# A change to a kernel

A Trainium2 kernel in raw Bass for eight cores. Each change is traced through the code before it is run; then its result is given, and at the end why.

## The inputs

From the reference program:

~~~python
D_MODEL = 1024
BATCH = 16
SEQ = 256
DEPTH = 1
DEC_BATCH = 4
DEC_SEQ = 4096
PAST_LEN = 512
GRID_W = 64
N_ATT_HEADS = 8
DIFF_HEAD_DIM = 64
V_HEAD_DIM = 2 * DIFF_HEAD_DIM
QK_WIDTH = N_ATT_HEADS * 2 * DIFF_HEAD_DIM
D_ATT = N_ATT_HEADS * V_HEAD_DIM
D_LRU = 1024
N_LRU_BLOCKS = 8
LRU_BLOCK = D_LRU // N_LRU_BLOCKS
CONV_WIDTH = 4
LRU_C = 8.0
D_MIX = D_ATT + D_LRU
SPLITS = (QK_WIDTH, 2 * QK_WIDTH, 2 * QK_WIDTH + D_ATT, 2 * QK_WIDTH + 2 * D_ATT, 2 * QK_WIDTH + 2 * D_ATT + D_LRU)
D_IN_TOTAL = 2 * QK_WIDTH + 2 * D_ATT + 2 * D_LRU
ROPE_BASE = 10000.0
Q_BLOCK = 128
EPS = 1e-6
def setup_inputs(seed: int = 0) -> dict:
    key = jax.random.key(seed)
    ks = jax.random.split(key, 32)
    f32 = jnp.float32
    nrm = lambda k, s, sc: jax.random.normal(k, s, f32) * sc
    a0 = jax.random.uniform(ks[20], (DEPTH, 2, D_LRU), f32, 0.9, 0.999)
    s0 = a0 ** (1.0 / LRU_C)
    return {
        "x_prompt": nrm(ks[0], (BATCH, SEQ, D_MODEL), 1.0),
        "x_sample": nrm(ks[1], (DEC_BATCH, DEC_SEQ, D_MODEL), 1.0),
        "cache_k": nrm(ks[2], (DEC_BATCH, DEPTH, PAST_LEN, N_ATT_HEADS, 2 * DIFF_HEAD_DIM), 1.0),
        "cache_v": nrm(ks[3], (DEC_BATCH, DEPTH, PAST_LEN, N_ATT_HEADS, V_HEAD_DIM), 1.0),
        "state_lru": nrm(ks[4], (DEC_BATCH, DEPTH, 2, D_LRU), 0.5),
        "c": nrm(ks[5], (DEC_BATCH, D_MODEL), 1.0),
        "c_ctx": nrm(ks[6], (D_MODEL,), 1.0),
        "w_ada": nrm(ks[7], (DEPTH, D_MODEL, 3 * D_MODEL), 0.5 * D_MODEL ** -0.5),
        "b_ada": nrm(ks[8], (DEPTH, 3 * D_MODEL), 0.02),
        "g_pre": 1.0 + nrm(ks[9], (DEPTH, D_MODEL), 0.02),
        "w_in": nrm(ks[10], (DEPTH, D_MODEL, D_IN_TOTAL), D_MODEL ** -0.5),
        "lambda_q1": nrm(ks[11], (DEPTH, DIFF_HEAD_DIM), 0.1),
        "lambda_k1": nrm(ks[12], (DEPTH, DIFF_HEAD_DIM), 0.1),
        "lambda_q2": nrm(ks[13], (DEPTH, DIFF_HEAD_DIM), 0.1),
        "lambda_k2": nrm(ks[14], (DEPTH, DIFF_HEAD_DIM), 0.1),
        "g_subln": 1.0 + nrm(ks[15], (DEPTH, V_HEAD_DIM), 0.02),
        "conv_w": nrm(ks[16], (DEPTH, CONV_WIDTH, D_LRU), CONV_WIDTH ** -0.5),
        "conv_b": nrm(ks[17], (DEPTH, D_LRU), 0.02),
        "w_rgate": nrm(ks[18], (DEPTH, 2, N_LRU_BLOCKS, LRU_BLOCK, LRU_BLOCK), LRU_BLOCK ** -0.5),
        "b_rgate": nrm(ks[19], (DEPTH, 2, D_LRU), 0.02),
        "w_igate": nrm(ks[21], (DEPTH, 2, N_LRU_BLOCKS, LRU_BLOCK, LRU_BLOCK), LRU_BLOCK ** -0.5),
        "b_igate": nrm(ks[22], (DEPTH, 2, D_LRU), 0.02),
        "lru_lambda": jnp.log(s0) - jnp.log1p(-s0),
        "w_out": nrm(ks[23], (DEPTH, D_MIX, D_MODEL), D_MIX ** -0.5),
        "g_post": 1.0 + nrm(ks[24], (DEPTH, D_MODEL), 0.02),
    }
~~~

## The kernel

This version passes the check below. Parts that the changes do not touch are left out, as marked.

~~~python
import contextlib
import numpy as np
import concourse.bass as bass
import concourse.mybir as mybir
from concourse.bass_utils import run_bass_kernel_spmd
F32 = mybir.dt.float32
BF16 = mybir.dt.bfloat16
AF = mybir.ActivationFunctionType
ALU = mybir.AluOpType
AX = mybir.AxisListType
NCORES = 8
T_S = 4096
# ... lines 13 to 18 stand in the diff
NJ = 8
NU = 146
NJOB = 10
# ... lines 22 to 38 left out
COST = {"K": 1.75, "Q": 1.75, "X": 1.75, "LG": 1.75, "PK": 1.75, "PQ": 1.75, "V": 1.85, "G": 1.85, "PT": 1.8, "C": 1.1,
# ... lines 40 to 44 left out
LRU_AT = [("X", 7, 0), ("X", 6, 3), ("C", 7, 6), ("X", 5, 8), ("C", 6, 11), ("R", 0, 12), ("I", 0, 13), ("X", 4, 15), ("C", 5, 17),
          ("R", 1, 18), ("I", 1, 19), ("R", 2, 21), ("I", 2, 22), ("X", 3, 24), ("C", 4, 27), ("X", 2, 30), ("C", 3, 33),
          ("R", 3, 38), ("I", 3, 39), ("R", 4, 41), ("I", 4, 42), ("X", 1, 44), ("C", 2, 47), ("R", 5, 49), ("I", 5, 50),
          ("X", 0, 52), ("C", 1, 55), ("C", 0, 58), ("R", 6, 64), ("I", 6, 65), ("R", 7, 67), ("I", 7, 68), ("R", 8, 70), ("I", 8, 71),
          ("X", 8, 74), ("LG", 0, 79), ("R", 9, 85), ("I", 9, 86), ("R", 10, 88), ("I", 10, 89), ("R", 11, 91), ("I", 11, 92),
          ("C", 8, 94), ("LG", 1, 98), ("R", 12, 106), ("I", 12, 107), ("R", 13, 109), ("I", 13, 110), ("LG", 2, 103),
          ("LG", 3, 114), ("LG", 4, 122)]
def plan_fill():
# ... lines 53 to 75 left out
    for i in range(20):
        for hc in range(2):
            at = 38 + 3.375 * (2 * i + hc) if i < 16 else NU + 8 + i
            want.append((LAST + at, len(want), "O", i, hc))
# ... lines 80 to 104 left out
def plan_steps():
# ... lines 106 to 117 left out
    for k, (kind, h, n) in enumerate(FILL):
# ... lines 119 to 172 left out
        if kind == "X" and n == 8 and h + 1 < NJ:
            put("POOL", s + 1, "load_wx", h + 1, 0)
        if kind == "LG" and n == 4 and h + 1 < NJ:
            put("POOL", s + 1, "load_wl", h + 1, 0)
        if kind == "I" and n == 13 and h + 1 < NJ:
            put("POOL", s + 1, "load_wt", h + 1, 0)
        if kind == "G" and n == 4 and h + 1 < NH:
            put("POOL", s + 1, "load_wg", h + 1, 0)
        if kind == "CK" and h + 1 < NH:
            put("POOL", s + 1, "load_ck", h + 1, 0)
    for h in range(NH):
        for b in range(5):
            e = pair_end(h, b) + (5 if b == 0 else 1)
            put("DVE", e + 1, "squares", h, b)
            put("POOL", e + 1, "rstd", h, b)
            put("DVE", e + 4, "apply", h, b)
    for h in range(1, NH):
        done = max(slot_of(*f) for f in FILL if f[1] == h - 1 and f[0] in ("Q", "K", "V", "PK", "PQ", "PT"))
        put("POOL", done + 1, "load_wq", h, 0)
        put("POOL", NU * (h - 1) + 131, "load_cv", h, 0)
# ... lines 193 to 197 left out
assert min(slot_of("G", NH - 1, b) for b in range(5)) > WO_SLOT
def bcast_last(ap2, n):
    return bass.AP(ap2.tensor, ap2.offset, list(ap2.ap) + [[0, n]])
# ... lines 201 to 203 left out
def build_program():
    nc = bass.Bass("TRN2", target_bir_lowering=False)
    def din(name, shape, dt=F32):
        return nc.dram_tensor(name, list(shape), dt, kind="ExternalInput").ap()
    def dout(name, shape):
        return nc.dram_tensor(name, list(shape), F32, kind="ExternalOutput").ap()
    xs = din("xs", [T_S, 1024])
    xp = din("xp", [T_P, 1024])
    ck = din("ck", [512, 1024])
# ... lines 213 to 222 stand in the diff
    rope_d = din("rope", [8, 128, 2, 512])
    w_x = din("w_x", [8, 1024, 128])
    w_gl = din("w_gl", [8, 1024, 128])
    w_gate = din("w_gate", [128, 8 * 4 * 128])
    lru_vec = din("lru_vec", [128, 8 * 14])
    w_out = din("w_out", [2048, 1024])
    lam_v = din("lam_v", [128, 256])
    gsub_r = din("gsub_r", [128, 128])
# ... lines 231 to 237 left out
    place = [(nc.sbuf_base + 31) // 32 * 32]
    def sb(name, free, dt):
        n = int(np.prod(free))
        nb = (n * (4 if dt == F32 else 2) + 31) // 32 * 32
        assert place[0] + nb <= nc.sbuf_usable_end, (name, place[0], nb)
        ap = nc.alloc_sbuf_tensor_at(name, [128, n], dt, offset=place[0]).ap()
        place[0] += nb
        if len(free) == 2:
            ap = ap.rearrange("p (a b) -> p a b", a=free[0])
        elif len(free) == 3:
            ap = ap.rearrange("p (a b c) -> p a b c", a=free[0], b=free[1])
        return ap
    ident = sb("ident", [128], BF16)
    pmat = sb("pmat_t", [128], BF16)
    modAB = sb("modAB", [16, 2], F32)
    nlam = sb("nlam", [2], F32)
    gs = sb("gs", [128], F32)
    lvec = sb("lvec", [8, 14], F32)
    lcon = sb("lcon", [8, 8], F32)
    st_out = sb("st_out", [8, 4], F32)
    small = sb("small", [64], F32)
    zero_c = sb("zero_c", [1], F32)
    nhalf = sb("nhalf", [4], F32)
    ht_place = place[0]
    hT = sb("hT", [8, T_S + T_P], BF16)
    after_hT = place[0]
    wq = sb("wq", [8, 384], BF16)
    wga = sb("wga", [8, 128], BF16)
    wx = sb("wx", [8, 128], BF16)
    wgl = sb("wgl", [8, 128], BF16)
# ... lines 268 to 275 stand in the diff
    vp = sb("vp", [4, 130], BF16)
    shared = place[0]
    gatt = [sb("gatt%d" % i, [4, 128], F32) for i in range(2)]
# ... lines 279 to 293 left out
    lru_place = place[0]
# ... lines 295 to 303 left out
    sg = sb("sg", [512], F32)
    lru_b = sb("lru_b", [512], BF16)
    after_lru = place[0]
# ... lines 307 to 326 stand in the diff
    mix7 = [sb("mix7_%d" % i, [512], BF16) for i in range(2)]
    junk = sb("junk", [512], BF16)
    ss_e = sb("ss_e", [20, 2], F32)
    vr_e = sb("vr_e", [20], F32)
    rs_e = sb("rs_e", [20], F32)
    assert place[0] <= after_lru
    place[0] = ht_place
# ... lines 334 to 337 left out
    assert place[0] <= after_hT
# ... lines 339 to 341 left out
    def bank(i):
        return PS[:, i, :] if i < 4 else (PV[:, i - 4, :] if i < 6 else PF[:, i - 6, :])
    def bank_bf(i):
        return bank(i).bitcast(BF16)
# ... lines 346 to 365 left out
    wqkv_v = [w_qkv[h].rearrange("(kc p) n -> p kc n", p=128) for h in range(NH)]
    wga_v = [w_ga[h].rearrange("(kc p) n -> p kc n", p=128) for h in range(NH)]
    wada_v = w_ada.rearrange("(kc p) n -> p kc n", p=128)
    wx_v = [w_x[j].rearrange("(kc p) n -> p kc n", p=128) for j in range(NJ)]
    wgl_v = [w_gl[j].rearrange("(kc p) n -> p kc n", p=128) for j in range(NJ)]
# ... lines 371 to 376 left out
    with contextlib.ExitStack() as st:
        def sem(name):
            return st.enter_context(nc.semaphore(name))
# ... lines 380 to 400 stand in the diff
        s_a_hT = sem("a_hT")
        s_pe_fill = sem("pe_fill")
        s_evac = [sem("evac%d" % i) for i in range(2)]
# ... lines 404 to 411 left out
        s_p_ones = sem("p_ones")
# ... lines 413 to 462 left out
        def gate_of(h, b):
            return gat7[b] if h == NH - 1 else gatt[(5 * h + b) % 2]
        def read_out(e, kind, h, n):
# ... lines 466 to 480 stand in the diff
                    read_out(e, SWAP[kind], h, n)
# ... lines 482 to 488 stand in the diff
            def mix_store(h, b):
                t0 = T_OWN if b == 0 else (b - 1) * 512
                read_out(e, "MT", h, b)
# ... lines 492 to 551 left out
        def pool_program(e):
            e.memset(ident, 0.0).then_inc(s_p_ident, 1)
            e.wait_ge(s_p_ident, 1)
            e.affine_select(out=ident, in_=ident, pattern=[[-1, 128]], compare_op=ALU.not_equal, fill=1.0, base=0,
                            channel_multiplier=1).then_inc(s_p_ident, 1)
            e.memset(zero_c, 0.0).then_inc(s_p_ones, 1)
            e.memset(nhalf, -0.5).then_inc(s_p_ones, 1)
            e.memset(vh[:, :, 128:130], 1.0).then_inc(s_p_ones, 1)
            e.memset(vp[:, :, 128:130], 1.0).then_inc(s_p_ones, 1)
            def load_wq(h):
                if h > 0:
                    e.wait_ge(s_pe_fill, max(FIDX[f] for f in FILL if f[1] == h - 1 and f[0] in ("Q", "K", "V", "PK", "PQ", "PT")) + 1)
                e.dma_start(out=wq, in_=wqkv_v[h], max_dma_last_dim=4096).then_inc(s_d_wq, 16)
            def load_wga(h):
                if h > 0:
                    written(e, "G", h - 1, 4)
                e.dma_start(out=wga, in_=wga_v[h], max_dma_last_dim=4096).then_inc(s_d_wga, 16)
            def load_wx(j):
                if j > 0:
                    written(e, "X", j - 1, 8)
                e.dma_start(out=wx, in_=wx_v[j], max_dma_last_dim=4096).then_inc(s_d_wx, 16)
            def load_wgl(j):
                if j > 0:
                    written(e, "LG", j - 1, 4)
                e.dma_start(out=wgl, in_=wgl_v[j], max_dma_last_dim=4096).then_inc(s_d_wgl, 16)
            def load_wt(j):
                if j > 0:
                    written(e, "I", j - 1, 13)
                e.dma_start(out=wt.rearrange("p a b -> p (a b)"), in_=w_gate[:, j * 512:(j + 1) * 512], max_dma_last_dim=4096).then_inc(s_d_wt, 16)
            def load_ck(h):
                if h > 0:
                    written(e, "CK", h - 1, 0)
                e.dma_start(out=ckb, in_=ck_v[:, :, h * 128:(h + 1) * 128], max_dma_last_dim=4096).then_inc(s_d_ck, 16)
            def load_cv(h):
# ... lines 586 to 604 stand in the diff
                r = RIDX[SWAP[kind], h, g]
                read_out(e, kind, h, g)
                if h > 0:
# ... lines 608 to 612 left out
                e.tensor_tensor(dst, rt1, rt2, ALU.add).then_inc(s_p_rope, 1)
            def gate_scale(h, b):
# ... lines 615 to 617 left out
                e.tensor_tensor(ga, ga, bcast_mid(gs, 4), ALU.mult).then_inc(s_p_gg, 1)
            def sub_rstd(h, b):
# ... lines 620 to 623 left out
                e.tensor_scalar(vr_j, ss_j, 1.0 / 128, EPS, ALU.mult, ALU.add).then_inc(s_p_vr, 1)
# ... lines 625 to 627 left out
                e.tensor_tensor(rs_j, vr_j, nhalf, ALU.pow).then_inc(s_p_rs, 1)
# ... lines 629 to 637 left out
            def gate_square(j, s):
# ... lines 639 to 642 left out
                e.tensor_tensor(Mset[k % NSET], Aset[k % NSET], Aset[k % NSET], ALU.mult).then_inc(s_p_M, 1)
            def load_wO():
                e.wait_ge(s_v_lo, 5 * NJ)
                e.wait_ge(s_d_lo, 16 * 5 * NJ)
                for c4 in range(4):
                    e.dma_start(out=wO[:, c4 * 4:(c4 + 1) * 4, :], in_=wout_v[:, c4 * 4:(c4 + 1) * 4, :],
                                max_dma_last_dim=4096).then_inc(s_d_wO, 16)
            def out_rstd(i):
                e.wait_ge(s_a_so, 2 * i + 2)
                e.tensor_tensor(vr_e[:, i:i + 1], ss_e[:, i, 0:1], ss_e[:, i, 1:2], ALU.add).then_inc(s_p_ve, 1)
                e.wait_ge(s_p_ve, 2 * i + 1)
                e.tensor_scalar(vr_e[:, i:i + 1], vr_e[:, i:i + 1], 1.0 / 1024, EPS, ALU.mult, ALU.add).then_inc(s_p_ve, 1)
                e.wait_ge(s_p_ve, 2 * i + 2)
                e.tensor_tensor(rs_e[:, i:i + 1], vr_e[:, i:i + 1], nhalf[:, 0:1], ALU.pow).then_inc(s_p_ro, 1)
            def out_add(i):
                e.wait_ge(s_v_yt, i + 1)
                e.wait_ge(s_d_xr[i % 4], 16 * (i // 4 + 1))
                e.tensor_tensor(yt[i % 4], yt[i % 4], xr[i % 4], ALU.add).then_inc(s_p_yt, 1)
            def add_states(j, n):
                c = G_ORDER[n]
                if c == 8:
                    e.wait_ge(s_v_st, 4 * (j + 1))
                    e.tensor_tensor(hf[0], hf[0], hf[1], ALU.add).then_inc(s_p_hs, 1)
# ... lines 666 to 672 stand in the diff
                        rope_add(n[0], h, n[1])
                    elif step == "ub":
                        chunk_bf16(h, n)
# ... lines 676 to 681 left out
                    elif step == "rstd":
                        sub_rstd(h, n)
                    elif step == "load_wq":
                        load_wq(h)
                    elif step == "load_wg":
                        load_wga(h)
                    elif step == "load_wx":
                        load_wx(h)
                    elif step == "load_wl":
                        load_wgl(h)
                    elif step == "load_wt":
                        load_wt(h)
                    elif step == "load_ck":
                        load_ck(h)
                    elif step == "load_cv":
                        load_cv(h)
# ... lines 698 to 700 left out
                        out_rstd(h)
                    elif step == "out_add":
                        out_add(h)
# ... lines 704 to 748 stand in the diff
                p, job, t, nt = unit(u)
                if U >= 2:
                    e.wait_ge(s_a_E, U - 1)
# ... lines 752 to 760 left out
                for kk in range(2):
                    for m in range(2):
                        x = mm(bank(2 * (U % 2) + m)[:, kk * 256:(kk + 1) * 256], kt_ap(job, 2 * t + kk)[m * 64:(m + 1) * 64, :],
                               q_ap(job)[m * 64:(m + 1) * 64, :], True, True)
                x.then_inc(s_pe_S, 1)
            def values(U):
# ... lines 767 to 769 left out
                if U == 0:
                    e.wait_ge(s_p_ones, 4)
# ... lines 772 to 779 left out
                for kk in range(2):
                    for m in range(2):
                        for qs in range(2):
                            x = mm(region(2 * m + qs), Et[U % 3][:, m, kk * 256 + qs * 128:kk * 256 + (qs + 1) * 128], v_ap(job, 2 * t + kk),
# ... lines 784 to 788 left out
            def project(k, w, c):
                for kc in range(8):
                    x = mm(fbank(k), w[:, kc, :], hT[:, kc, hcols(c)], kc == 0, kc == 7)
                x.then_inc(s_pe_fill, 1)
            def project_tiles(k, w, cols, n):
                for ii, c in enumerate(cols):
                    for kc in range(8):
                        x = mm(fbank(k)[:, ii * n:(ii + 1) * n], hT[:, kc, c], w[:, kc, :], kc == 0 and ii == 0, kc == 7, True)
                x.then_inc(s_pe_fill, 1)
            def rope_swap(k, kind, h, g):
                read_out(e, SWAP[kind], h, g)
                mm(fbank(k), pmat, qb, True, True).then_inc(s_pe_fill, 1)
            def cache_k(k, h):
                e.wait_ge(s_d_ck, 16 * (h + 1))
                for t in range(4):
                    x = e.transpose(out=fbank(k).bitcast(BF16)[:, t * 128:(t + 1) * 128], in_=ckb[:, t, :], identity=ident)
                x.then_inc(s_pe_fill, 1)
            def mix_transposes(k, h, b):
                e.wait_ge(s_v_att, 5 * h + b + 1)
                for ii in range(4):
                    x = e.transpose(out=fbank(k).bitcast(BF16)[:, ii * 128:(ii + 1) * 128], in_=att_b[:, ii, :], identity=ident)
# ... lines 810 to 822 left out
            def lru_gate(k, j, s, which):
                c, d = DC[s]
                e.wait_ge(s_p_ub, 9 * j + C_ORDER.index(c) + 1)
                mm(fbank(k), wt[:, 2 * d + which, :], ub[uslot(c)], True, True).then_inc(s_pe_fill, 1)
            def project_out(k, i, hc):
# ... lines 828 to 831 left out
                for c in range(15):
                    mm(fbank(k), mt[b % 2][:, c, cols], wO[:, c if c < 7 else c + 1, hc * 512:(hc + 1) * 512], c == 0, False)
                read_out(e, "MT", NH - 1, b)
                mm(fbank(k), mix7[b % 2][:, cols], wO[:, 7, hc * 512:(hc + 1) * 512], False, True).then_inc(s_pe_fill, 1)
            def fill(k):
# ... lines 837 to 856 left out
                elif kind == "X":
# ... lines 858 to 871 left out
            e.wait_ge(s_d_pmat, 16)
# ... lines 873 to 878 left out
                while k < NF and FILL_SLOT[k] == U:
                    fill(k)
                    k += 1
# ... lines 882 to 902 stand in the diff
                e.wait_ge(s_v_mod, 3)
                e.wait_ge(s_pe_tr, 4 * g + 4)
                for kc in (2, 3):
                    x = act(hT[:, kc, g * 512:(g + 1) * 512], bank_bf(pb + 1)[:, (kc % 2) * 512:(kc % 2) * 512 + 512], AF.Identity,
                            modAB[:, 8 + kc, j:j + 1], modAB[:, kc, j:j + 1])
                x.then_inc(s_a_hT, 1)
# ... lines 909 to 915 stand in the diff
                if U >= 3:
                    e.wait_ge(s_pe_AV, U - 2)
                b = 2 * (U % 2)
                act(Et[U % 3].rearrange("p a b -> p (a b)"), PS[:, b:b + 2, :].rearrange("p a b -> p (a b)"), AF.Exp, 0.125).then_inc(s_a_E, 1)
# ... lines 920 to 927 left out
            def lru_r(j, s):
# ... lines 929 to 934 left out
                act(Aset[k % NSET], fbank(f), AF.Tanh, 0.5, lcon[:, j, d:d + 1]).then_inc(s_evac[f % 2], 1)
            def lru_i(j, s):
# ... lines 937 to 940 left out
                act(Iset[k % NSET], fbank(f), AF.Tanh, 0.5, lcon[:, j, 2 + d:3 + d]).then_inc(s_evac[f % 2], 1)
                read_out(e, "R", j, s)
                act(Aset[k % NSET], Aset[k % NSET], AF.Exp, lcon[:, j, 4 + d:5 + d], lcon[:, j, 4 + d:5 + d]).then_inc(s_a_ex, 1)
            def roots(j, q):
                for s in BATCHES[q]:
                    k = NDC * j + s
                    e.wait_ge(s_p_M, k + 1)
                    act(Mset[k % NSET], Mset[k % NSET], AF.Sqrt, -1.0, 1.0).then_inc(s_a_sq, 1)
# ... lines 949 to 952 left out
            def out_squares(i, hc):
                written(e, "O", i, hc)
                if 2 * i + hc > 0:
                    e.wait_ge(s_a_so, 2 * i + hc)
                e.activation(out=junk, in_=fbank(FIDX["O", i, hc]), func=AF.Square, scale=1.0, bias=0.0,
                             accum_out=ss_e[:, i, hc:hc + 1]).then_inc(s_a_so, 1)
# ... lines 959 to 973 left out
                        out_squares(h, n)
        def vector_program(e):
            e.wait_ge(s_a_cs, 1)
# ... lines 977 to 1001 stand in the diff
                e.wait_ge(s_pe_tr, 4 * g + 4)
                for kc in (0, 1, 4, 5, 6, 7):
# ... lines 1004 to 1028 stand in the diff
                written(e, kind, h, g)
                if r > 0:
                    pk, ph, pg = ROPES[r - 1]
# ... lines 1032 to 1035 left out
                e.tensor_tensor(rt1, fbank(k), tab[r % 2][:, 0, :], ALU.mult).then_inc(s_evac[k % 2], 1)
            def rope_second(kind, h, g):
                k, r = FIDX[kind, h, g], RIDX[SWAP[kind], h, g]
                written(e, kind, h, g)
                e.tensor_tensor(rt2, fbank(k), tab[r % 2][:, 1, :], ALU.mult).then_inc(s_evac[k % 2], 1)
# ... lines 1041 to 1070 left out
            def gate(h, b):
# ... lines 1072 to 1075 left out
                e.scalar_tensor_tensor(ga, ga, 1.0, fbank(k), ALU.add, ALU.mult).then_inc(s_evac[k % 2], 1)
# ... lines 1077 to 1082 left out
            def finish_job(h, p):
# ... lines 1084 to 1091 left out
                e.reciprocal(rden, a_[:, :, 128]).then_inc(s_v_rd, 1)
                e.wait_ge(s_v_rd, n + 1)
                e.tensor_scalar(rden[:, 2:4], rden[:, 2:4], nlam[:, 0:1], None, ALU.mult).then_inc(s_v_rd2, 1)
                for qs in range(2):
                    e.tensor_scalar(a_[:, qs, 0:128], a_[:, qs, 0:128], rden[:, qs:qs + 1], None, ALU.mult).then_inc(s_v_o1, 1)
                e.wait_ge(s_v_rd2, n + 1)
                for qs in range(2):
                    e.wait_ge(s_v_o1, 2 * n + qs + 1)
                    e.scalar_tensor_tensor(o_j[:, 2 * (p % 2) + qs, :], a_[:, 2 + qs, 0:128], rden[:, 2 + qs:3 + qs], a_[:, qs, 0:128],
                                           ALU.mult, ALU.add).then_inc(s_v_o, 1)
            def sub_squares(h, b):
# ... lines 1103 to 1106 left out
                e.tensor_tensor(osq, o_j, o_j, ALU.mult).then_inc(s_v_osq, 1)
# ... lines 1108 to 1110 left out
                e.tensor_reduce(ss_j, osq, AX.X, ALU.add).then_inc(s_v_ss, 1)
# ... lines 1112 to 1147 left out
            def take_conv(j, c):
# ... lines 1149 to 1156 left out
                e.tensor_scalar(uf[uslot(c)], fbank(k), lvec[:, j, 5:6], None, ALU.add).then_inc(s_evac[k % 2], 1)
            def gated_input(j, s):
# ... lines 1159 to 1161 left out
                e.scalar_tensor_tensor(Iset[k % NSET], Iset[k % NSET], 1.0, uf[uslot(c)], ALU.add, ALU.mult).then_inc(s_v_iu, 1)
            def scan(j, s):
# ... lines 1164 to 1168 left out
                e.tensor_tensor(I_, I_, Mset[k % NSET], ALU.mult).then_inc(s_v_im, 1)
# ... lines 1170 to 1183 left out
                elif d == 0:
# ... lines 1185 to 1187 left out
                    e.tensor_tensor_scan(hf[c % 2], A_, I_, init, ALU.mult, ALU.add).then_inc(s_v_sc, 1)
                else:
                    init = lcon[:, j, 7:8] if c == 7 else hb[(c + 1) % 4][:, 0:1]
                    e.tensor_tensor_scan(hb[c % 4][:, ::-1], A_[:, ::-1], I_[:, ::-1], init, ALU.mult, ALU.add).then_inc(s_v_sc, 1)
            def prompt_states(j):
                e.wait_ge(s_v_sc, NDC * j + 14)
                for q in range(2):
                    e.tensor_scalar(st_out[:, j, 2 * q:2 * q + 1], hf[0][:, q * 256 + 255:q * 256 + 256], 0.5, None, ALU.mult).then_inc(s_v_st, 1)
                    e.tensor_scalar(st_out[:, j, 2 * q + 1:2 * q + 2], hf[1][:, q * 256:q * 256 + 1], 0.5, None, ALU.mult).then_inc(s_v_st, 1)
            def gate_path(j, n):
                k = FIDX["LG", j, n]
                e.wait_ge(s_a_gg, 5 * j + n + 1)
                e.scalar_tensor_tensor(sg, sg, 1.0, fbank(k), ALU.add, ALU.mult).then_inc(s_evac[k % 2], 1)
            def lru_out(j, n):
# ... lines 1202 to 1207 left out
                e.scalar_tensor_tensor(lru_b, hf[0] if c == 8 else hb[c], 0.25, sg, ALU.mult, ALU.mult).then_inc(s_v_lo, 1)
            def take_out(i, hc):
                k = FIDX["O", i, hc]
                e.wait_ge(s_a_so, 2 * i + hc + 1)
                if i >= 4:
                    e.wait_ge(s_d_y[i % 4], 16 * (i // 4))
                e.tensor_copy(yt[i % 4][:, hc * 512:(hc + 1) * 512], fbank(k)).then_inc(s_evac[k % 2], 1)
            def out_scale(i):
# ... lines 1216 to 1221 left out
                e.scalar_tensor_tensor(yt[i % 4], yt[i % 4], rs_e[:, i:i + 1], Gs[:, j, :], ALU.mult, ALU.mult).then_inc(s_v_yt, 1)
# ... lines 1223 to 1276 left out
def _rope_tables(rev):
    s = np.arange(T_S)
    t = (T_S - 1 - s) if rev else s
    row = (t // 64).astype(np.float32)
    col = (t % 64).astype(np.float32)
    inv = (np.float32(10000.0) ** (-np.arange(16, dtype=np.float32) * np.float32(2.0) / np.float32(32))).astype(np.float32)
    cos = np.zeros((128, T_S), np.float32)
    ssin = np.zeros((128, T_S), np.float32)
    for jj in range(128):
        d = jj % 64
        pos = row if d < 32 else col
        ang = (pos * inv[d % 16]).astype(np.float32)
        cos[jj] = np.cos(ang)
        sgn = -1.0 if (d % 32) < 16 else 1.0
        ssin[jj] = sgn * np.sin(ang)
    return np.ascontiguousarray(np.stack([cos.reshape(128, 8, 512), ssin.reshape(128, 8, 512)], axis=2).transpose(1, 0, 2, 3))
def kernel(x_prompt, x_sample, cache_k, cache_v, state_lru, c, c_ctx, w_ada, b_ada, g_pre, w_in,
           lambda_q1, lambda_k1, lambda_q2, lambda_k2, g_subln, conv_w, conv_b,
           w_rgate, b_rgate, w_igate, b_igate, lru_lambda, w_out, g_post):
    f = lambda a: np.ascontiguousarray(np.asarray(a, dtype=np.float32))
    x_prompt, x_sample, cache_k, cache_v, state_lru = map(f, (x_prompt, x_sample, cache_k, cache_v, state_lru))
    c, c_ctx, w_ada, b_ada, g_pre, w_in = map(f, (c, c_ctx, w_ada, b_ada, g_pre, w_in))
    w_out, g_post, g_subln, conv_w, conv_b = map(f, (w_out, g_post, g_subln, conv_w, conv_b))
# ... lines 1300 to 1305 left out
    perm = np.array([jj + 16 if (jj % 32) < 16 else jj - 16 for jj in range(128)])
    pmat = np.zeros((128, 128), np.float32)
    pmat[perm, np.arange(128)] = 1.0
    w_qkv = np.empty((8, 1024, 384), np.float32)
    w_ga = np.empty((8, 1024, 128), np.float32)
    w_x = np.empty((8, 1024, 128), np.float32)
    w_gl = np.empty((8, 1024, 128), np.float32)
    for h in range(8):
# ... lines 1314 to 1317 left out
        w_qkv[h] = np.concatenate([q, k, v], axis=1)
        w_ga[h] = g
        w_x[h] = W[:, 4096 + h * 128:4096 + (h + 1) * 128]
# ... lines 1321 to 1330 stand in the diff
    in_maps = []
    for core in range(NCORES):
        b, half = core // 2, core % 2
# ... lines 1334 to 1339 left out
        cs = np.stack([c[b].reshape(8, 128).T, c_ctx.reshape(8, 128).T], axis=-1)
        taps = np.zeros((5, 1024), np.float32)
# ... lines 1342 to 1347 left out
        lru_vec = np.stack([col(vv) for vv in vecs], axis=-1)
        wg = np.stack([w_rgate[0, df], w_igate[0, df], w_rgate[0, db], w_igate[0, db]], axis=1)
        wg = np.ascontiguousarray(wg.transpose(2, 0, 1, 3)).reshape(128, 8 * 4 * 128)
# ... lines 1351 to 1357 stand in the diff
    res = run_bass_kernel_spmd(nc, in_maps, core_ids=list(range(NCORES)))
    y_prompt = np.empty((16, 256, 1024), np.float32)
    y_sample = np.empty((4, 4096, 1024), np.float32)
    new_k = np.empty((16, 1, 256, 8, 128), np.float32)
    new_v = np.empty((16, 1, 256, 8, 128), np.float32)
    new_st = np.empty((16, 1, 2, 1024), np.float32)
    for core in range(NCORES):
# ... lines 1365 to 1372 left out
        yp = r["y_p"].reshape(2, 256, 1024)
        nkk = r["nk"].reshape(2, 256, 8, 128)
        nvv = r["nv"].reshape(2, 256, 8, 128)
# ... lines 1376 to 1380 left out
        st = r["nst"].reshape(128, 8, 2, 2)
        for s in range(2):
            sf = st[:, :, s, 0].T.reshape(1024)
            sb = st[:, :, s, 1].T.reshape(1024)
# ... lines 1385 to 1389 left out
~~~

## The check

Each version is built for the chip and then run in the instruction-level simulator with its race detector on. The run must end, and the outputs must be finite and agree with the reference within bounds. A version can fail by a data race, a semaphore race, a deadlock, NaN or inf, wrong values, a read of memory that it has not written, or a refusal by the build. The simulator fills memory that was never written with NaN and refuses most reads of bytes that still belong to an earlier tile.

## Change 1, to the kernel above

~~~diff
--- before.py
+++ after.py
@@ -13,6 +13,7 @@
 T_OWN = 2048
 T_P = 512
 NTOK = T_OWN + T_P
+NXT = 8
 EPS = 1e-6
 LAM_INIT = 0.2
 NH = 8
@@ -213,10 +214,9 @@
     cv = din("cv", [512, 1024])
     cs_d = din("cs", [128, 16])
     w_ada = din("w_ada", [1024, 3072])
-    bada_ss = din("bada_ss", [128, 16])
-    bada_g = din("bada_g", [128, 1024])
+    bada_r = din("bada_r", [2, 3072])
     gpre_c = din("gpre_c", [128, 8])
-    gpost_r = din("gpost_r", [128, 1024])
+    gpost_r = din("gpost_r", [2, 1024])
     w_qkv = din("w_qkv", [8, 1024, 384])
     w_ga = din("w_ga", [8, 1024, 128])
     pmat_d = din("pmat", [128, 128])
@@ -268,8 +268,10 @@
     wt = sb("wt", [4, 128], BF16)
     tab = [sb("tab%d" % i, [2, 512], F32) for i in range(2)]
     ckb = sb("ckb", [4, 128], BF16)
+    kt_place = place[0]
     kT = sb("kT", [512 + T_S], BF16)
     qT = sb("qT", [T_OWN], BF16)
+    after_qT = place[0]
     vh = sb("vh", [36, 130], BF16)
     kTp = sb("kTp", [T_P], BF16)
     qTp = sb("qTp", [T_P], BF16)
@@ -307,20 +309,25 @@
     place[0] = shared
     cs_t = sb("cs_t", [8, 2], F32)
     cs_a = sb("cs_a", [8, 2], F32)
-    csb = sb("csb", [8, 2, 128], F32)
-    bss = sb("bss", [16], F32)
     gpre_t = sb("gpre_t", [8], F32)
-    bg_t = sb("bg_t", [1024], F32)
-    gpo_t = sb("gpo_t", [1024], F32)
     lam_t = sb("lam_t", [4, 64], F32)
     lam_p = sb("lam_p", [2, 64], F32)
     lsp = sb("lsp", [8, 2], F32)
+    pick = sb("pick", [2, 128], F32)
+    one2 = sb("one2", [2], F32)
+    modrow = sb("modrow", [3072], F32)
+    wa = [sb("wa%d" % i, [8, 384], F32) for i in range(2)]
+    xt = [sb("xt%d" % i, [1024], F32) for i in range(NXT)]
+    xn = [sb("xn%d" % i, [1024], BF16) for i in range(4)]
+    sqj = sb("sqj", [1024], BF16)
+    ssq = sb("ssq", [36], F32)
+    var = sb("var", [36], F32)
+    rstd = sb("rstd", [36], F32)
+    assert place[0] <= nc.sbuf_usable_end
+    place[0] = kt_place
     Gs0 = sb("Gs0", [2, 1024], F32)
-    wa = [sb("wa%d" % i, [8, 256], F32) for i in range(2)]
-    xt = [sb("xt%d" % i, [1024], F32) for i in range(6)]
-    xn = [sb("xn%d" % i, [1024], BF16) for i in range(4)]
-    ssq = sb("ssq", [40], F32)
-    rstd = sb("rstd", [40], F32)
+    gpo_t = sb("gpo_t", [1024], F32)
+    assert place[0] <= after_qT
     place[0] = lru_place
     wO = sb("wO", [16, 1024], BF16)
     gat7 = [sb("gat7_%d" % i, [4, 128], F32) for i in range(5)]
@@ -380,21 +387,28 @@
         s_bar = sem("bar")
         s_d_par = sem("d_par")
         s_d_wa = [sem("d_wa%d" % i) for i in range(2)]
-        s_d_xt = [sem("d_xt%d" % i) for i in range(6)]
+        s_d_xt = [sem("d_xt%d" % i) for i in range(NXT)]
+        s_d_cs = sem("d_cs")
+        s_d_row = sem("d_row")
         s_d_pmat = sem("d_pmat")
         s_d_gs = sem("d_gs")
         s_p_ident = sem("p_ident")
         s_a_cs = sem("a_cs")
         s_v_cs = sem("v_cs")
         s_pe_mod = sem("pe_mod")
+        s_v_row = sem("v_row")
+        s_v_pick = sem("v_pick")
+        s_pe_col = sem("pe_col")
         s_v_mod = sem("v_mod")
+        s_v_grow = sem("v_grow")
+        s_pe_gb = sem("pe_gb")
         s_v_gs = sem("v_gs")
         s_v_lam = sem("v_lam")
         s_a_lam = sem("a_lam")
         s_a_lsp = sem("a_lsp")
         s_a_ssq = sem("a_ssq")
-        s_a_rt = sem("a_rt")
-        s_v_rc = sem("v_rc")
+        s_p_var = sem("p_var")
+        s_p_rstd = sem("p_rstd")
         s_v_xn = sem("v_xn")
         s_pe_tr = sem("pe_tr")
         s_v_hT = sem("v_hT")
@@ -466,15 +480,17 @@
             k = FIDX[kind, h, n]
             e.wait_ge(s_evac[k % 2], k // 2 + 1)
         def sync_program(e):
-            for t_, d_ in ((cs_t.rearrange("p a b -> p (a b)"), cs_d), (bss, bada_ss), (gpre_t, gpre_c), (bg_t, bada_g),
-                           (gpo_t, gpost_r), (lam_t.rearrange("p a b -> p (a b)"), lam_v), (gs, gsub_r),
-                           (lvec.rearrange("p a b -> p (a b)"), lru_vec)):
-                e.dma_start(out=t_, in_=d_).then_inc(s_d_par, 16)
+            e.dma_start(out=cs_t.rearrange("p a b -> p (a b)"), in_=cs_d).then_inc(s_d_cs, 16)
+            e.dma_start(out=modrow[0:2, :], in_=bada_r).then_inc(s_d_row, 16)
             for ti in range(36):
-                if ti >= 6:
-                    e.wait_ge(s_v_xn, ti - 5)
+                if ti == NXT:
+                    for t_, d_ in ((gpre_t, gpre_c), (gpo_t[0:2, :], gpost_r), (lam_t.rearrange("p a b -> p (a b)"), lam_v), (gs, gsub_r),
+                                   (lvec.rearrange("p a b -> p (a b)"), lru_vec)):
+                        e.dma_start(out=t_, in_=d_).then_inc(s_d_par, 16)
+                if ti >= NXT:
+                    e.wait_ge(s_v_xn, ti - NXT + 1)
                 src = xs[ti * 128:(ti + 1) * 128, :] if ti < 32 else xp[(ti - 32) * 128:(ti - 31) * 128, :]
-                e.dma_start(out=xt[ti % 6], in_=src).then_inc(s_d_xt[ti % 6], 16)
+                e.dma_start(out=xt[ti % NXT], in_=src).then_inc(s_d_xt[ti % NXT], 16)
             def load_table(r):
                 if r >= 2:
                     kind, h, n = ROPES[r - 2]
@@ -482,7 +498,7 @@
                 e.dma_start(out=tab[r % 2], in_=rope_d[ROPES[r][2]]).then_inc(s_d_tab[r % 2], 16)
             load_table(0)
             load_table(1)
-            e.wait_ge(s_v_gs, 16)
+            e.wait_ge(s_v_gs, 4)
             e.dma_start(out=gs_d, in_=Gs0.rearrange("p a b -> p (a b)")).then_inc(s_d_gs, 16)
             e.wait_ge(s_d_gs, 16)
             border(e, 1)
@@ -586,19 +602,28 @@
                 if h > 0:
                     e.wait_ge(s_pe_AV, NU * (h - 1) + 2 + 18 * 7 + 2)
                 e.dma_start(out=vh[:, 0:4, 0:128], in_=cv_v[:, :, h * 128:(h + 1) * 128], max_dma_last_dim=4096).then_inc(s_d_cv, 16)
-            for pi in range(12):
+            def token_rstd(g):
+                e.wait_ge(s_a_ssq, 4 * g + 4)
+                e.tensor_scalar(var[:, 4 * g:4 * g + 4], ssq[:, 4 * g:4 * g + 4], 1.0 / 1024, EPS, ALU.mult, ALU.add).then_inc(s_p_var, 1)
+                e.wait_ge(s_p_var, g + 1)
+                e.tensor_tensor(rstd[:, 4 * g:4 * g + 4], var[:, 4 * g:4 * g + 4], nhalf, ALU.pow).then_inc(s_p_rstd, 1)
+            e.wait_ge(s_p_ones, 4)
+            for pi in range(8):
                 if pi >= 2:
                     e.wait_ge(s_pe_mod, pi - 1)
-                e.dma_start(out=wa[pi % 2], in_=wada_v[:, :, pi * 256:(pi + 1) * 256]).then_inc(s_d_wa[pi % 2], 16)
-                if pi == 7:
-                    e.dma_start(out=pmat, in_=pmat_d, max_dma_last_dim=4096).then_inc(s_d_pmat, 16)
-                    load_wq(0)
-                    load_ck(0)
-                    load_cv(0)
-                    load_wga(0)
-                    load_wx(0)
-                    load_wgl(0)
-                    load_wt(0)
+                e.dma_start(out=wa[pi % 2], in_=wada_v[:, :, pi * 384:(pi + 1) * 384]).then_inc(s_d_wa[pi % 2], 16)
+                if pi in (3, 5):
+                    token_rstd(pi // 2 - 1)
+            e.dma_start(out=pmat, in_=pmat_d, max_dma_last_dim=4096).then_inc(s_d_pmat, 16)
+            load_wq(0)
+            load_ck(0)
+            load_cv(0)
+            load_wga(0)
+            load_wx(0)
+            load_wgl(0)
+            load_wt(0)
+            for g in range(2, 9):
+                token_rstd(g)
             border(e, 1)
             e.memset(xl, 0.0).then_inc(s_p_xl0, 1)
             def rope_add(kind, h, g):
@@ -666,7 +691,6 @@
                 else:
                     e.wait_ge(s_v_sc, NDC * j + PIECE[c, 0] + 1)
                     e.tensor_tensor(hb[c], hf[c % 2], hb[c], ALU.add).then_inc(s_p_hs, 1)
-            e.wait_ge(s_p_ones, 4)
             for U in range(U_MIN, U_MAX):
                 for step, h, n in STEPS["POOL"].get(U, []):
                     if step == "rope":
@@ -704,45 +728,59 @@
         def tensor_program(e):
             def mm(out, lhsT, rhs, start, stop, skip=False):
                 return e.matmul(out, lhsT=lhsT, rhs=rhs, start=start, stop=stop, skip_group_check=skip)
-            def mod_shift_scale(pi):
+            def mod_rows(pi, b):
                 e.wait_ge(s_d_wa[pi % 2], 16 * (pi // 2 + 1))
-                for o2 in range(2):
-                    oc = pi * 2 + o2
-                    for kc in range(8):
-                        i = mm(bank(7)[:, oc * 2:oc * 2 + 2], wa[pi % 2][:, kc, o2 * 128:(o2 + 1) * 128], cs_a[:, kc, :], kc == 0, kc == 7)
+                for kc in range(8):
+                    i = mm(bank(b)[0:2, 0:384], cs_a[:, kc, :], wa[pi % 2][:, kc, :], kc == 0, kc == 7)
                 i.then_inc(s_pe_mod, 1)
-            def mod_gate(pi):
-                e.wait_ge(s_d_wa[pi % 2], 16 * (pi // 2 + 1))
+            def mod_columns():
+                e.wait_ge(s_v_row, 6)
+                for oc in range(16):
+                    i = mm(bank(5)[:, oc * 2:oc * 2 + 2], modrow[0:2, oc * 128:(oc + 1) * 128], one2[0:2, :], oc == 0, oc == 15, True)
+                i.then_inc(s_pe_col, 1)
+            def gate_broadcast():
+                e.wait_ge(s_v_grow, 1)
                 for j in range(2):
-                    if pi > 8:
-                        e.wait_ge(s_v_gs, 4 * (pi - 9) + 2 * j + 1)
-                    for kc in range(8):
-                        i = mm(bank(j)[:, 0:256], csb[:, kc, j, :], wa[pi % 2][:, kc, :], kc == 0, kc == 7)
-                i.then_inc(s_pe_mod, 1)
-            def h_transposes(g, i):
-                ti = 4 * g + i
-                pb = (g % 2) * 4
-                if i == 0 and g >= 2:
+                    for hc in range(2):
+                        i = mm(bank(4 + 2 * j + hc), pick[0:2, j, :], modrow[0:2, 2048 + hc * 512:2560 + hc * 512], True, True)
+                i.then_inc(s_pe_gb, 1)
+            def group_free(g):
+                if g >= 2:
                     e.wait_ge(s_v_hT, g - 1)
                     e.wait_ge(s_a_hT, g - 1)
-                if ti == 4:
+            def h_transposes(g):
+                pb = (g % 2) * 4
+                group_free(g)
+                if g == 1:
                     e.wait_ge(s_v_mod, 1)
-                e.wait_ge(s_v_xn, ti + 1)
-                for kc in range(8):
-                    x = e.transpose(out=bank_bf(pb + kc // 2)[:, (kc % 2) * 512 + i * 128:(kc % 2) * 512 + (i + 1) * 128],
-                                    in_=xn[i][:, kc * 128:(kc + 1) * 128], identity=ident)
-                x.then_inc(s_pe_tr, 1)
-            e.wait_ge(s_v_cs, 3)
-            for pi in range(8):
-                mod_shift_scale(pi)
+                for i in range(4):
+                    e.wait_ge(s_v_xn, 4 * g + i + 1)
+                    for kc in range(8):
+                        x = e.transpose(out=bank_bf(pb + kc // 2)[:, (kc % 2) * 512 + i * 128:(kc % 2) * 512 + (i + 1) * 128],
+                                        in_=xn[i][:, kc * 128:(kc + 1) * 128], identity=ident)
+                    x.then_inc(s_pe_tr, 1)
+            e.wait_ge(s_v_cs, 2)
+            for pi in range(6):
+                if pi >= 2:
+                    e.wait_ge(s_v_row, pi - 1)
+                mod_rows(pi, 6 + pi % 2)
+            e.wait_ge(s_v_pick, 2)
+            mod_columns()
             e.wait_ge(s_p_ident, 2)
             for g in range(9):
-                for i in range(4):
-                    h_transposes(g, i)
-            e.wait_ge(s_v_hT, 9)
-            e.wait_ge(s_a_hT, 9)
-            for pi in range(8, 12):
-                mod_gate(pi)
+                if g == 3:
+                    group_free(3)
+                    mod_rows(6, 4)
+                    e.wait_ge(s_v_row, 7)
+                elif g == 4:
+                    group_free(4)
+                    mod_rows(7, 0)
+                    e.wait_ge(s_v_row, 8)
+                elif g == 5:
+                    group_free(5)
+                    gate_broadcast()
+                    e.wait_ge(s_v_gs, 4)
+                h_transposes(g)
             border(e, 1)
             def scores(U):
                 h, u = divmod(U, NU)
@@ -882,21 +920,20 @@
         def scalar_program(e):
             def act(out, in_, func, scale=1.0, bias=0.0):
                 return e.activation(out=out, in_=in_, func=func, scale=scale, bias=bias)
-            e.wait_ge(s_d_par, 128)
+            e.wait_ge(s_d_cs, 16)
             act(cs_a, cs_t, AF.Tanh, 0.5).then_inc(s_a_cs, 1)
-            e.wait_ge(s_v_lam, 2)
-            act(small[:, 2:4], small[:, 0:2], AF.Exp).then_inc(s_a_lam, 1)
-            act(lsp, lvec[:, :, 10:12], AF.Exp, -1.0).then_inc(s_a_lsp, 1)
-            e.wait_ge(s_a_lsp, 1)
-            act(lsp, lsp, AF.Ln, 1.0, 1.0).then_inc(s_a_lsp, 1)
+            def lambdas():
+                e.wait_ge(s_v_lam, 2)
+                act(small[:, 2:4], small[:, 0:2], AF.Exp).then_inc(s_a_lam, 1)
+                act(lsp, lvec[:, :, 10:12], AF.Exp, -1.0).then_inc(s_a_lsp, 1)
+                e.wait_ge(s_a_lsp, 1)
+                act(lsp, lsp, AF.Ln, 1.0, 1.0).then_inc(s_a_lsp, 1)
             def square_sum(ti):
-                e.wait_ge(s_d_xt[ti % 6], 16 * (ti // 6 + 1))
-                if ti >= 4:
-                    e.wait_ge(s_pe_tr, ti - 3)
-                e.activation(out=xn[ti % 4], in_=xt[ti % 6], func=AF.Square, scale=1.0, bias=0.0,
+                e.wait_ge(s_d_xt[ti % NXT], 16 * (ti // NXT + 1))
+                if ti > 0:
+                    e.wait_ge(s_a_ssq, ti)
+                e.activation(out=sqj, in_=xt[ti % NXT], func=AF.Square, scale=1.0, bias=0.0,
                              accum_out=ssq[:, ti:ti + 1]).then_inc(s_a_ssq, 1)
-                e.wait_ge(s_a_ssq, ti + 1)
-                act(ssq[:, ti:ti + 1], ssq[:, ti:ti + 1], AF.Sqrt, 1.0 / 1024, EPS).then_inc(s_a_rt, 1)
             def modulate(g):
                 j = 0 if g < 8 else 1
                 pb = (g % 2) * 4
@@ -909,7 +946,12 @@
             for g in range(9):
                 for i in range(4):
                     square_sum(4 * g + i)
-                modulate(g)
+                if g == 2:
+                    lambdas()
+                if g >= 2:
+                    modulate(g - 2)
+            modulate(7)
+            modulate(8)
             border(e, 1)
             def weights(U):
                 e.wait_ge(s_pe_S, U + 1)
@@ -977,25 +1019,32 @@
             e.scalar_tensor_tensor(cs_a, cs_a, 1.0, cs_t, ALU.add, ALU.mult).then_inc(s_v_cs, 1)
             e.wait_ge(s_v_cs, 1)
             e.tensor_scalar(cs_a, cs_a, 0.5, None, ALU.mult).then_inc(s_v_cs, 1)
-            e.wait_ge(s_v_cs, 2)
-            e.tensor_copy(csb, bcast_last(cs_a.rearrange("p a b -> p (a b)"), 128).rearrange("p (a b) c -> p a b c", a=8)).then_inc(s_v_cs, 1)
-            e.tensor_tensor(lam_p, lam_t[:, 0:2, :], lam_t[:, 2:4, :], ALU.mult).then_inc(s_v_lam, 1)
-            e.wait_ge(s_v_lam, 1)
-            e.tensor_reduce(small[:, 0:2], lam_p, AX.X, ALU.add).then_inc(s_v_lam, 1)
-            e.wait_ge(s_a_lam, 1)
-            e.tensor_tensor(small[:, 4:5], small[:, 2:3], small[:, 3:4], ALU.subtract).then_inc(s_v_lam, 1)
-            e.wait_ge(s_v_lam, 3)
-            e.tensor_scalar(nlam[:, 0:1], small[:, 4:5], LAM_INIT, -1.0, ALU.add, ALU.mult).then_inc(s_v_lam, 1)
-            e.tensor_scalar(gs, gs, (1.0 - LAM_INIT) * 0.5, None, ALU.mult)
-            e.tensor_scalar(lcon[:, :, 0:4], lvec[:, :, 6:10], 0.5, None, ALU.mult)
-            e.wait_ge(s_a_lsp, 2)
-            e.tensor_scalar(lcon[:, :, 4:6], lsp, -4.0, None, ALU.mult)
-            e.tensor_scalar(lcon[:, :, 6:8], lvec[:, :, 12:14], 2.0, None, ALU.mult)
+            e.wait_ge(s_p_ident, 2)
+            e.tensor_copy(one2[0:2, :], ident[0:2, 0:2]).then_inc(s_v_pick, 1)
+            e.tensor_copy(pick[0:2, :, :], bcast_last(ident[0:2, 0:2], 128)).then_inc(s_v_pick, 1)
+            def lambdas():
+                e.wait_ge(s_d_par, 80)
+                e.tensor_tensor(lam_p, lam_t[:, 0:2, :], lam_t[:, 2:4, :], ALU.mult).then_inc(s_v_lam, 1)
+                e.wait_ge(s_v_lam, 1)
+                e.tensor_reduce(small[:, 0:2], lam_p, AX.X, ALU.add).then_inc(s_v_lam, 1)
+                e.wait_ge(s_a_lam, 1)
+                e.tensor_tensor(small[:, 4:5], small[:, 2:3], small[:, 3:4], ALU.subtract).then_inc(s_v_lam, 1)
+                e.wait_ge(s_v_lam, 3)
+                e.tensor_scalar(nlam[:, 0:1], small[:, 4:5], LAM_INIT, -1.0, ALU.add, ALU.mult).then_inc(s_v_lam, 1)
+                e.tensor_scalar(gs, gs, (1.0 - LAM_INIT) * 0.5, None, ALU.mult)
+                e.tensor_scalar(lcon[:, :, 0:4], lvec[:, :, 6:10], 0.5, None, ALU.mult)
+                e.wait_ge(s_a_lsp, 2)
+                e.tensor_scalar(lcon[:, :, 4:6], lsp, -4.0, None, ALU.mult)
+                e.tensor_scalar(lcon[:, :, 6:8], lvec[:, :, 12:14], 2.0, None, ALU.mult)
             def normalise(ti):
-                e.wait_ge(s_a_rt, ti + 1)
-                e.reciprocal(rstd[:, ti:ti + 1], ssq[:, ti:ti + 1]).then_inc(s_v_rc, 1)
-                e.wait_ge(s_v_rc, ti + 1)
-                e.tensor_scalar(xn[ti % 4], xt[ti % 6], rstd[:, ti:ti + 1], None, ALU.mult).then_inc(s_v_xn, 1)
+                e.wait_ge(s_p_rstd, ti // 4 + 1)
+                if ti >= 4:
+                    e.wait_ge(s_pe_tr, ti - 3)
+                e.tensor_scalar(xn[ti % 4], xt[ti % NXT], rstd[:, ti:ti + 1], None, ALU.mult).then_inc(s_v_xn, 1)
+            def take_rows(pi, b):
+                e.wait_ge(s_pe_mod, pi + 1)
+                row = modrow[0:2, pi * 384:(pi + 1) * 384]
+                e.tensor_tensor(row, bank(b)[0:2, 0:384], row, ALU.add).then_inc(s_v_row, 1)
             def modulate(g):
                 j = 0 if g < 8 else 1
                 pb = (g % 2) * 4
@@ -1004,25 +1053,38 @@
                     x = e.tensor_scalar(hT[:, kc, g * 512:(g + 1) * 512], bank_bf(pb + kc // 2)[:, (kc % 2) * 512:(kc % 2) * 512 + 512],
                                         modAB[:, 8 + kc, j:j + 1], modAB[:, kc, j:j + 1], ALU.mult, ALU.add)
                 x.then_inc(s_v_hT, 1)
-            e.wait_ge(s_pe_mod, 8)
-            e.tensor_tensor(modAB, bank(7)[:, 0:32].rearrange("p (a b) -> p a b", b=2), bcast_last(bss, 2), ALU.add).then_inc(s_v_mod, 1)
+            e.wait_ge(s_d_row, 16)
+            for pi in range(2):
+                take_rows(pi, 6 + pi % 2)
+            for i in range(4):
+                normalise(i)
+            for pi in range(2, 6):
+                take_rows(pi, 6 + pi % 2)
+            lambdas()
+            e.wait_ge(s_pe_col, 1)
+            e.tensor_copy(modAB, bank(5)[:, 0:32].rearrange("p (a b) -> p a b", b=2)).then_inc(s_v_mod, 1)
             e.wait_ge(s_v_mod, 1)
             e.tensor_scalar(modAB[:, 8:16, :], modAB[:, 8:16, :], 1.0, None, ALU.add).then_inc(s_v_mod, 1)
             e.wait_ge(s_v_mod, 2)
             e.tensor_tensor(modAB[:, 8:16, :], modAB[:, 8:16, :], bcast_last(gpre_t, 2), ALU.mult).then_inc(s_v_mod, 1)
             e.wait_ge(s_v_mod, 3)
             for g in range(9):
-                for i in range(4):
-                    normalise(4 * g + i)
-                modulate(g)
-            for q in range(4):
-                e.wait_ge(s_pe_mod, 9 + q)
-                for j in range(2):
-                    gsl = Gs0[:, j, q * 256:(q + 1) * 256]
-                    k = 4 * q + 2 * j
-                    e.tensor_tensor(gsl, bank(j)[:, 0:256], bg_t[:, q * 256:(q + 1) * 256], ALU.add).then_inc(s_v_gs, 1)
-                    e.wait_ge(s_v_gs, k + 1)
-                    e.tensor_tensor(gsl, gsl, gpo_t[:, q * 256:(q + 1) * 256], ALU.mult).then_inc(s_v_gs, 1)
+                if g > 0:
+                    for i in range(4):
+                        normalise(4 * g + i)
+                    modulate(g - 1)
+                if g == 3:
+                    take_rows(6, 4)
+                elif g == 4:
+                    take_rows(7, 0)
+                    e.wait_ge(s_v_row, 8)
+                    e.tensor_tensor(modrow[0:2, 2048:3072], modrow[0:2, 2048:3072], gpo_t[0:2, :], ALU.mult).then_inc(s_v_grow, 1)
+                elif g == 5:
+                    e.wait_ge(s_pe_gb, 1)
+                    for j in range(2):
+                        for hc in range(2):
+                            e.tensor_copy(Gs0[:, j, hc * 512:(hc + 1) * 512], bank(4 + 2 * j + hc)).then_inc(s_v_gs, 1)
+            modulate(8)
             border(e, 1)
             def rope_first(kind, h, g):
                 k, r = FIDX[kind, h, g], RIDX[kind, h, g]
@@ -1321,10 +1383,9 @@
         w_gl[h] = W[:, 5120 + h * 128:5120 + (h + 1) * 128]
     col = lambda vec: np.ascontiguousarray(vec.reshape(-1, 128).T)
     rep = lambda vec: np.ascontiguousarray(np.broadcast_to(vec[None, :], (128, vec.shape[0])))
-    bada_ss = col(b_ada[0, 0:2048])
-    bada_g = rep(b_ada[0, 2048:3072])
+    bada_r = np.ascontiguousarray(np.broadcast_to(b_ada[0][None, :], (2, 3072)))
     gpre_c = col(g_pre[0])
-    gpost_r = rep(g_post[0])
+    gpost_r = np.ascontiguousarray(np.broadcast_to(g_post[0][None, :], (2, 1024)))
     gsub_r = rep(g_subln[0])
     lam_v = np.ascontiguousarray(np.broadcast_to(np.concatenate([lq1[0], lq2[0], lk1[0], lk2[0]])[None, :], (128, 256)))
     ropes = {False: _rope_tables(False), True: _rope_tables(True)}
@@ -1351,7 +1412,7 @@
         in_maps.append({
             "xs": np.ascontiguousarray(xs), "xp": np.ascontiguousarray(xpp.reshape(T_P, 1024)),
             "ck": np.ascontiguousarray(cache_k[b, 0].reshape(512, 1024)), "cv": np.ascontiguousarray(cache_v[b, 0].reshape(512, 1024)),
-            "cs": np.ascontiguousarray(cs.reshape(128, 16)), "w_ada": w_ada[0], "bada_ss": bada_ss, "bada_g": bada_g,
+            "cs": np.ascontiguousarray(cs.reshape(128, 16)), "w_ada": w_ada[0], "bada_r": bada_r,
             "gpre_c": gpre_c, "gpost_r": gpost_r, "w_qkv": w_qkv, "w_ga": w_ga, "pmat": pmat, "rope": ropes[rev], "w_x": w_x, "w_gl": w_gl,
             "w_gate": wg, "lru_vec": np.ascontiguousarray(lru_vec.reshape(128, 8 * 14)), "w_out": w_out[0], "lam_v": lam_v, "gsub_r": gsub_r,
         })
~~~

### Trace

**Step 1. The hunks, in order.**
- `NXT = 8` sets the depth of the `xt` ring.
- DRAM inputs: `bada_ss` and `bada_g` become `bada_r` [2,3072]. `gpost_r` shrinks to [2,1024].
- SBUF: `csb`, `bss` and `bg_t` go. `pick`, `one2`, `modrow`, `sqj` and `var` arrive, `wa` becomes [8,384], and `Gs0` and `gpo_t` move onto `kT`/`qT`.
- Semaphores: `s_a_rt` and `s_v_rc` go. `s_d_cs`, `s_d_row`, `s_v_row`, `s_v_pick`, `s_pe_col`, `s_v_grow`, `s_pe_gb`, `s_p_var` and `s_p_rstd` arrive.
- Sync: loads are reordered, and the `s_v_gs` wait drops from 16 to 4.
- Pool: eight `wa` loads, `token_rstd`, and an earlier `s_p_ones` wait.
- PE: `mod_rows` on banks 6, 7, 4, 0; `mod_columns` on bank 5; `gate_broadcast` on banks 4 to 7. The waits `s_v_hT, 9` and `s_a_hT, 9` go.
- ACT: `lambdas` moves to g = 2, squares go to `sqj`, and `modulate` runs two groups late.
- DVE: `take_rows`, later `lambdas`, and `modulate` one group late.
- Host: arrays match the new inputs.

**Step 2. Space.** The small tiles ahead of `hT` take 2336 bytes and `hT` takes 73728. From `wq` through `vp` there are 48320 bytes, so `shared` starts at about 124384 plus the base.
The new block is 2816 (through `one2`) + 12288 + 24576 + 32768 + 8192 + 2048 + 480 = 83168, which ends at 207552. The Trainium skill gives about 208 KiB usable, 212992 bytes, leaving 5440 for an unprinted base. No excess is shown.
`Gs0` 8192 + `gpo_t` 4096 = 12288, against `kT` 9216 + `qT` 4096 = 13312. That assert holds.

**Step 3. Does anything write `kT` or `qT` while `Gs0` or `gpo_t` lives there?** Before the border Pool loads `ckb`, `vh`, `wq`, `wga`, `wx`, `wgl` and `wt`, none of them inside that range. Sync copies `Gs0` out after `e.wait_ge(s_v_gs, 4)` and waits for `s_d_gs, 16` before its border. The four copies give exactly 4.

**Step 4. Operands and arithmetic.** `mod_rows`: `cs_a[:, kc, :]` is [128,2] and `wa` is [128,384], so the output is [2,384] inside one bank.
`mod_columns`: K=2, `modrow[0:2, oc*128:...]` against a 2x2 identity gives column `oc` for both conditions. Only `oc == 0` starts. It clears the bits of bank 5, and the later matmuls use disjoint columns whose bits are clear, so they overwrite; the Trainium skill's PSUM page names this as a working idiom.
`pick[0:2, j, :]` is one on row j only, so `gate_broadcast` copies row j of `modrow` to 128 partitions. Columns `2048 + hc*512` to `2560 + hc*512` are 512 wide, one bank each.
The bias is in `modrow`, loaded and awaited by `s_d_row, 16`. The gate is multiplied by `gpo_t[0:2, :]`, giving (gate + bias) times g_post. Each `take_rows` has one PSUM input, which VectorE permits.

**Step 5. Start-up: can Pool, PE, DVE and ACT wait in a circle?** Pool loads pi 0, 1, 2 (needs `s_pe_mod` 1) and 3 (needs 2). PE gives both without any row wait.
Then `token_rstd(0)` needs `s_a_ssq` 4, and ACT's squares 0 to 3 need only DMAs and earlier squares. DVE takes rows 0 and 1, then normalises 0 to 3 on `s_p_rstd` 1.
Pool's pi=4 needs `s_pe_mod` 3: `mod_rows(2)` waits `s_v_row` 1, already given. Pi=5 needs 4, then `token_rstd(1)` needs 8 squares, which fit the eight slots. Pi=6 and 7 need 5 and 6, from `mod_rows(4)` and `(5)` after rows 3 and 4 are taken. This part advances.

**Step 6. `lambdas` joins DVE and ACT; does it stall?** DVE waits `s_d_par, 80`: five DMAs at `ti == NXT`, issued before the first `s_v_xn` wait. It gives `s_v_lam` 2, then waits `s_a_lam`.
ACT reaches `lambdas` after square 11, whose load waits `s_v_xn` 4. Tiles 0 to 3 are normalised earlier on DVE, so ACT arrives. `lvec` is covered through DVE's wait.

**Step 7. Group loop.** At g=1, PE waits `s_v_mod` 1, so bank 5 is read; `s_v_row` 6 already freed banks 6 and 7.
At g=3, `group_free(3)` needs both modulates of group 1: DVE's in its iteration 2, ACT's in its iteration 3. Squares 12 to 15 there need `s_v_xn` up to 8, given by DVE iteration 1. `mod_rows(6, 4)` uses freed bank 4. DVE, after tiles 12 to 15 (`s_pe_tr` 12, from group 2) and `modulate(2)`, takes it and gives `s_v_row` 7.
At g=4, bank 0 is free by `modulate(2)` on both engines. DVE needs `s_pe_tr` 16, which group 3 gives.
At g=5, `modulate(3)` on both engines frees banks 4 to 7. DVE needs `s_pe_tr` 20 from group 4, then copies four banks, and PE waits `s_v_gs` 4 before transposing into them.
At g=8, DVE needs `s_pe_tr` 32 from group 7. ACT's square 35 needs `s_v_xn` 28, normalised in iteration 6. The final modulates need 36, which PE supplies without them.

**Step 8. Ring reuse.** `xt` slot `ti % 8` is refilled after `s_v_xn` reaches `ti - 7`; that normalise follows `s_p_rstd`, which follows the square. `xn` waits `s_pe_tr` at `ti - 3`. `sqj` is rewritten after `s_a_ssq` shows the previous square complete. `wa` waits for the matmul two back. Each `s_d_wa` and `s_d_xt` slot holds one DMA in flight, so its count of 16 is unambiguous.

**Step 9. Pool's rstd.** The slices of `var` and `rstd` are [128,4], matching `nhalf`, and `s_p_ones, 4` precedes the `pow`. `s_p_var` g+1 orders the two Pool steps.

**Step 10. Are the last reads and writes before the border ordered?** PE no longer waits `s_v_hT` 9 and `s_a_hT` 9. Both engines run `modulate(8)` just before `border(e, 1)`, and PE later writes banks 0 to 3 and reads `hT`. The body of `border` is left out. If it signals completion, this closes; if it signals only dispatch, the last 1024 columns of `hT`, written by `modulate(7)` and `modulate(8)`, can race. The printed lines establish no failure. The final PE reads of `xn` are covered by DVE's `s_pe_tr` 36 wait.

**Step 11. Weighing.** Start-up, the three inserts at g = 3, 4, 5, and the values all trace through, and no fault is established. The riskiest new access is `gate_broadcast` over banks 4 to 7, closed by `group_free(5)` before it and `e.wait_ge(s_v_gs, 4)` after it. The residual doubt is the unprinted border after the dropped waits, where a data race would be the first failure. The forecast is a pass.

Verdict before the run: it passes the check (chance of passing: 78 in 100).

### Result

The version passed the check. It also gave the right result on a Trainium2 chip.

## Why change 1 passed

A near version failed with a semaphore race:

~~~text
SemaphoreRace: SP (I-181) increments semaphore 101:d_par from 16 to 32 and is not ordered after DVE (I-33262)'s wait for it >= 16, which can be met by SP (I-172) (incremented it to 16) and also by this update: on hardware the wait may pass after either.
~~~

From that version to this one:

~~~diff
--- before.py
+++ after.py
@@ -390,4 +390,5 @@
         s_d_xt = [sem("d_xt%d" % i) for i in range(NXT)]
         s_d_cs = sem("d_cs")
+        s_d_row = sem("d_row")
         s_d_pmat = sem("d_pmat")
         s_d_gs = sem("d_gs")
@@ -481,5 +482,5 @@
         def sync_program(e):
             e.dma_start(out=cs_t.rearrange("p a b -> p (a b)"), in_=cs_d).then_inc(s_d_cs, 16)
-            e.dma_start(out=modrow[0:2, :], in_=bada_r).then_inc(s_d_par, 16)
+            e.dma_start(out=modrow[0:2, :], in_=bada_r).then_inc(s_d_row, 16)
             for ti in range(36):
                 if ti == NXT:
@@ -1023,5 +1024,5 @@
             e.tensor_copy(pick[0:2, :, :], bcast_last(ident[0:2, 0:2], 128)).then_inc(s_v_pick, 1)
             def lambdas():
-                e.wait_ge(s_d_par, 96)
+                e.wait_ge(s_d_par, 80)
                 e.tensor_tensor(lam_p, lam_t[:, 0:2, :], lam_t[:, 2:4, :], ALU.mult).then_inc(s_v_lam, 1)
                 e.wait_ge(s_v_lam, 1)
@@ -1053,5 +1054,5 @@
                                         modAB[:, 8 + kc, j:j + 1], modAB[:, kc, j:j + 1], ALU.mult, ALU.add)
                 x.then_inc(s_v_hT, 1)
-            e.wait_ge(s_d_par, 16)
+            e.wait_ge(s_d_row, 16)
             for pi in range(2):
                 take_rows(pi, 6 + pi % 2)
~~~

The place most likely to break was the bias row that DVE adds in `take_rows`. It is loaded early into `modrow`, while five more parameter loads follow at `ti == NXT`. What keeps it right is `e.dma_start(out=modrow[0:2, :], in_=bada_r).then_inc(s_d_row, 16)` with `e.wait_ge(s_d_row, 16)`: one DMA, one semaphore, so only that load can meet the wait.

In the near version the bias load incremented `s_d_par`, and DVE waited `e.wait_ge(s_d_par, 16)`. The message says I-172 took the count to 16, while I-181's update to 32 was not ordered after that wait. Eight `xt` loads lie between the two, so I-181 is likely the `gpre_t` load.

The rule comes from the message, and the Trainium skill's DMA page supports it: with two DMAs in flight on one semaphore, a count of 16 can be filled by partial completions of both, so `modrow` could be read before it landed (not run on a chip).

The remaining five loads share `s_d_par` safely, because `e.wait_ge(s_d_par, 80)` asks for their full total, 5 × 16, and nothing printed adds more.

The trace in hindsight. The forecast was right. Steps 5 to 8 carried it, closing deadlock and bank reuse. The semaphore risk was only grazed: step 8 tested count ambiguity for `s_d_wa` and `s_d_xt`, step 4 merely cited `s_d_row, 16`, and step 6 counted five DMAs without asking about a partial threshold.

Step 5 is false in "after rows 3 and 4 are taken": `mod_rows(4)` and `mod_rows(5)` wait for `s_v_row` 3 and 4, which are rows 2 and 3 in that step's numbering from 0. Its conclusion stands.

Step 10 rested on the left-out `border`; step 2 on an unprinted base. The clean run settles both: the space sufficed, and no race was reported across the border.

To carry over. When a change splits parameter DMAs into early and late loads, check every wait below a shared semaphore's full total: if a later DMA's increment is ordered neither after that wait nor after the increments that the wait counts, the early load needs its own semaphore, such an order, or a wait for the full total.
